# A change to a kernel

A Trainium2 kernel in raw Bass. Each change is traced through the code before it is run; then its result is given, and at the end why.

## The inputs

From the reference program:

~~~python
D_MODEL = 1024
BATCH = 1
SEQ = 256
DEPTH = 2
D_POOL = D_MODEL // 2
POOL_WINDOWS = (2, 4, 8, 16)
N_POOL_GROUPS = len(POOL_WINDOWS)
POOL_GROUP = D_POOL // N_POOL_GROUPS
D_ATTN = D_MODEL // 2
HEAD_DIM = 64
N_HEADS = D_ATTN // HEAD_DIM
DILATED_PATTERNS = ((128, 1), (512, 4), (2048, 16))
Q_BLOCK = 128
D_IN = D_POOL + 3 * D_ATTN
D_FF = 2816
N_EXPERTS = 8
TOP_K = 2
D_FF_EXPERT = 3584
EPS = 1e-6
N_DENSE = (DEPTH + 1) // 2
N_MOE = DEPTH // 2
D_MIX = D_MODEL
N_HEADS_A = 4
N_HEADS_B = 4
N_HEADS_C = D_MIX // HEAD_DIM - N_HEADS_A - N_HEADS_B
ROPE_DIM = HEAD_DIM // 4
ROPE_THETA = 500000.0
MOBA_BLOCK = 256
MOBA_TOPK = 3
DSA_TOPK = 256
IDX_HEADS = 8
IDX_DIM = 64
N_MOD = 9
RMS_EPS = 1e-6
NEG = -1e30
D_IN_2 = sum(SPLIT_SIZES)
_drawn_inputs = setup_inputs
def setup_inputs(seed=0):
    out = dict(first_inputs(seed))
    for name, value in second_inputs(seed + 1).items():
        if name != "x":
            out[name + "_2"] = value
    return out
def setup_inputs(seed=0):
    import zlib
    import numpy as np
    out = dict(_drawn_inputs(seed))
    spreads = {}
    factors = {'b_ada_2': 2.671, 'norm_g_2': 2.771, 'qk_g_2': 8.0, 'out_g_2': 4.263}
    for name, (base, spread) in spreads.items():
        noise = np.random.default_rng([zlib.crc32(name.encode()), seed]).standard_normal(out[name].shape)
        drawn = base * np.exp(spread * noise) if base else spread * noise
        out[name] = __import__('jax').numpy.asarray(drawn.astype(out[name].dtype))
    for name, factor in factors.items():
        out[name] = (out[name] * factor).astype(out[name].dtype)
    return out
~~~

## The kernel

This version passes the check below. Parts that the changes do not touch are left out, as marked.

~~~python
from contextlib import ExitStack
import concourse.bass as bass
import numpy as np
from concourse import mybir
P = 128
T = 256
D = 1024
KB = D // P
TT = T // P
D_FF = 2816
D_FFX = 3584
NE = 8
# ... lines 13 to 24 left out
CAP = 96
# ... lines 26 to 37 left out
F_ORDER = (8, 9, 10, 11, 12, 0, 1, 2, 3, 4, 5, 6, 7, 13, 17, 14, 18, 15, 19, 16, 20)
# ... lines 39 to 42 left out
FX = D_FFX // P
# ... lines 44 to 47 left out
STREAM = [IN1, OUTP, FF, IN1, OUTP, NE * FX] + [FF, IN2, OUTP, FF] * 2
STARTS = [sum(STREAM[:i]) for i in range(len(STREAM) + 1)]
# ... lines 50 to 52 left out
MOE_STAGE = 5
# ... lines 54 to 81 left out
def build(nc, x_in, wstream, astream, crow, wpool, wrouter, vectors, consts, out):
# ... lines 83 to 88 left out
    with ctx:
        def sb(name, shape, dtype=fp32):
            return ctx.enter_context(nc.sbuf_tensor(name, shape, dtype))
        def sem(name):
            return ctx.enter_context(nc.semaphore(name))
# ... lines 94 to 96 left out
        xT = sb("xT", [P, KB, T])
        hT = sb("hT", [P, KB, T])
# ... lines 99 to 127 left out
        hid_hi = sb("hid_hi", [P, 2, T], fp32r)
        hid_lo = sb("hid_lo", [P, 2, T], fp32r)
# ... lines 130 to 142 left out
        ye = pT[:, :, :, :].rearrange("p a t c -> p (a t c)")
        wd_hi, wd_lo = (a.rearrange("p (b d) t -> p b (d t)", b=2) for a in (a_hi, a_lo))
# ... lines 145 to 156 left out
        both = sb("both", [P, 3 * KB + 1])
# ... lines 158 to 169 left out
        ps = ctx.enter_context(nc.psum_tensor("ps", [P, 8, 512], fp32))
# ... lines 171 to 176 left out
        tile_used = sem("tile_used")
# ... lines 178 to 195 left out
        final_sq = sem("final_sq")
# ... lines 197 to 201 left out
        pair_ready = sem("pair_ready")
# ... lines 203 to 248 left out
        ye_out = sem("ye_out")
# ... lines 250 to 265 left out
        xsilu_ready = sem("xsilu_ready")
        xmul_ready = sem("xmul_ready")
        xturn_ready = sem("xturn_ready")
        xhid_hi = sem("xhid_hi")
# ... lines 270 to 275 stand in the diff
        sg_wide = sem("sg_wide")
        raw_wide = sem("raw_wide")
        hid_wide = sem("hid_wide")
        diag_wide = sem("diag_wide")
# ... lines 280 to 318 left out
        def moe_tile(n):
            return (STARTS[MOE_STAGE] + n) % NS, 16 * ((STARTS[MOE_STAGE] + n) // NS + 1)
        GATHER, MIX, TURN_BACK, TURN = (20, 23), 18, (23, 25), 14
        PIECE = 16
        PIECES = CAP // PIECE
# ... lines 324 to 356 left out
        def tile_half(stage, i, h):
            w = 2 * D if stage in IN_STAGE[:2] and i >= IN1_F else TILE
# ... lines 359 to 382 left out
        def weigh_bank(pair):
            return ps[:, (3, 4, 5, 3)[pair], 0:T]
        def o_sum_bank(j):
            return 2 if j < 4 else 6
        def o_root_of(j):
            return o_sq[j] if j < 2 else sq[:, j + 2:j + 3, :]
        def last_bank(j):
            return 2 * ((NE - 1 + j // 2) % 2) + j % 2
        def index_bank(i):
            return 4 + i % 4
        def head_part(n, half):
            if HEADS[n] in FFN_STAGE:
                return slice(half * D, (half + 1) * D)
            cut = UP if n else TILE // 2
            return slice(half * cut, cut + half * (TILE - cut))
# ... lines 398 to 405 left out
        for stage in Y_STAGE:
            if stage == MOE_STAGE:
# ... lines 408 to 415 left out
        def _(sp):
            first_tile = {}
            def tile(i, a, b):
                at, c = divmod(i - STARTS[MOE_STAGE], FX)
                if not 0 < at < NE - 1:
                    return wstream[i, :, a:b]
                if at not in first_tile:
                    if at == 1:
                        sp.wait_ge(order_ready, 1)
                    first_tile[at] = nc.sync.value_load(order[0:1, RANK[at]:RANK[at] + 1], min_val=STARTS[MOE_STAGE],
                                                        max_val=STARTS[MOE_STAGE] + (NE - 1) * FX)
                return wstream[bass.ds(first_tile[at] + c, 1), :, a:b].rearrange("a p n -> p (a n)")
            def load(i, up, down):
# ... lines 429 to 431 left out
                if down:
                    sp.dma_start(ring[:, s, UP:TILE], tile(i, UP, TILE)).then_inc(down_in[s], 16)
            def up_free(i):
                stage = max(n for n in range(len(STREAM)) if STARTS[n] <= i)
                if stage == MOE_STAGE:
                    sp.wait_ge(up_used, i - STARTS[stage] + 1)
                elif stage in FFN_STAGE:
                    sp.wait_ge(split_ready, 2 * SPLITS[stage] + up_part(i - STARTS[stage]) + 1)
                else:
                    sp.wait_ge(tile_used, i + 1)
            sp.dma_start(vec[:, :], vectors).then_inc(x_loaded, 16)
            sp.dma_start(xT[:, :, :], x_in).then_inc(x_loaded, 16)
# ... lines 444 to 449 left out
            first, after_moe = STARTS[MOE_STAGE] + NS, STARTS[MOE_STAGE] + NE * FX
# ... lines 451 to 455 left out
            for i in range(NS, N_TILES):
# ... lines 457 to 460 left out
                sp.wait_ge(tile_used, i - NS + 1)
                load(i, False, True)
            for a, b in ((0, 6), (6, KB)):
                sp.wait_ge(x_ready, KB * 10 + b)
                sp.dma_start(out[:, a:b, :], xT[:, a:b, :]).then_inc(stored, 16)
            sp.wait_ge(stored, 32)
        @block.gpsimd
        def _(pool):
            nc.gpsimd.memset(ones[:, :], 1.0).then_inc(const_set, 1)
            nc.gpsimd.memset(win[0][:, :, 0:16], 0.0).then_inc(const_set, 1)
            nc.gpsimd.memset(win[1][:, :, 0:16], 0.0).then_inc(const_set, 1)
            nc.gpsimd.memset(upad[:, :, 0:16], 0.0).then_inc(const_set, 1)
            pool.wait_ge(const_set, 4)
# ... lines 474 to 482 stand in the diff
            def ada_first(g):
                at = g * ADA_PER
                for i in range(ADA_SLOTS):
                    if at:
                        pool.wait_ge(ada_used, at)
                    pool.dma_start(ada_w[:, i, :], astream[at + i]).then_inc(ada_in[i], 16)
# ... lines 489 to 519 left out
            def zero_slots():
                nc.gpsimd.memset(zeros, 0.0).then_inc(zero_set, 1)
                pool.wait_ge(zero_set, 1)
                for e in range(1, NE):
                    pool.dma_start(slot_rows[e * CAP:(e + 1) * CAP, :], zeros[0:CAP, :]).then_inc(zero_rows, 16)
                pool.dma_start(slot_out[(NE - 1) * CAP:NE * CAP, :], zeros[0:CAP, :]).then_inc(zero_rows, 16)
            def zero_outputs():
                pool.wait_ge(zero_rows, 16 * NE)
                pool.dma_start(slot_out[0:(NE - 1) * CAP, :], slot_rows[CAP:NE * CAP, :]).then_inc(zero_outs, 16)
# ... lines 529 to 548 left out
            row()
            ada_first(0)
# ... lines 551 to 553 left out
            ada_rest(0)
            norm(2)
            windows(1)
            norm(3)
# ... lines 558 to 569 stand in the diff
            pool.wait_ge(as_ready, KB * (SPLIT_INPUTS.index("c2") + 1))
            row()
            ada_first(2)
            norm(7)
            ada_rest(2)
            ada_first(3)
# ... lines 576 to 581 left out
        def _(act):
# ... lines 583 to 585 left out
            def head(n, half, unused=True):
                stage, at = HEADS[n], head_part(n, half)
                q = SPLITS[stage]
                act.wait_ge(tile_in[STARTS[stage] % NS], 16 * (STARTS[stage] // NS + 1))
                if at.stop > UP:
                    act.wait_ge(down_in[STARTS[stage] % NS], 16 * (STARTS[stage] // NS + 1))
                if q >= 2 and unused:
                    act.wait_ge(split_used, q - 1)
                nc.scalar.activation(w_hi[:, q % 2, at], ring[:, STARTS[stage] % NS, at], ACT.Copy)\
                    .then_inc(head_hi, 1)
# ... lines 596 to 598 left out
            def norm(n):
# ... lines 600 to 602 left out
                if n in HEADS and n and not early and n != 5:
                    head(n, 0)
                    head(n, 1)
                if n == 5:
                    act.wait_ge(both_roots, 1)
                for k in range(KB):
                    if n:
                        act.wait_ge(x_ready, KB * (n - 1 - (n == 5)) + k + 1)
                    nc.scalar.activation(sq[:, k, :], xT[:, k, :], ACT.Square,
                                         scale=both[:, KB + k:KB + k + 1] if n == 5 else D ** -0.5)\
                        .then_inc(sq_ready, 1)
                if early and HEADS[n] not in FFN_STAGE:
                    head(n, 1)
                if n in SECOND_AT:
                    second(n, 0).then_inc(second_hi, 1)
                if n == 0:
                    head(n, 0)
                if n == 3:
                    act.wait_ge(split_used, SPLITS[MOE_STAGE])
# ... lines 622 to 630 left out
                if n in HEADS:
                    if n == 0:
                        head(n, 1)
                    act.sem_inc(hi_ready, 1 if HEADS[n] in FFN_STAGE else 2)
                if n < 3:
                    split_input(f"n{n}", hT, h_ready, KB * n)
                elif n >= 5:
                    for k in range(KB):
                        act.wait_ge(normed, KB * (n - 5) + k + 1)
                        if k == 0:
                            act.wait_ge(mod_done, MOD_BATCH[n])
                        shift = mod[:, (n - 5) // 3, 3 * ((n - 5) % 3) * KB + k:
# ... lines 643 to 650 stand in the diff
                        second(n, 1).then_inc(hi_ready, 1)
                    else:
                        hi_tile(stage, 1)
            def second(n, half):
                stage, at = HEADS[n], slice(half * D, (half + 1) * D)
                r, q = (STARTS[stage] + 1) % NS, (SPLITS[stage] + 1) % 2
                act.wait_ge(split_used, SPLITS[stage])
                act.wait_ge(tile_in[r], 16 * ((STARTS[stage] + 1) // NS + 1))
                return nc.scalar.activation(w_hi[:, q, at], ring[:, r, at], ACT.Copy)
            def split_input(name, src, ready, before):
                for k in range(KB):
                    act.wait_ge(ready, before + k + 1)
                    nc.scalar.activation(a_hi[:, k, :], src[:, k, :], ACT.Copy).then_inc(ah_ready, 1)
            def hi(stage, i, a, b):
                act.wait_ge(tile_in[(STARTS[stage] + i) % NS], 16 * ((STARTS[stage] + i) // NS + 1))
                if b >= UP:
                    act.wait_ge(down_in[(STARTS[stage] + i) % NS], 16 * ((STARTS[stage] + i) // NS + 1))
                q = SPLITS[stage] + i
                nc.scalar.activation(w_hi[:, q % 2, a:b], ring[:, (STARTS[stage] + i) % NS, a:b], ACT.Copy)\
# ... lines 670 to 682 left out
            def in_copies(m, first=0, end=None):
                stage = IN_STAGE[m]
                for n, (i, kind, at, last) in list(enumerate(UNITS[m // 2]))[first:end]:
                    bank = unit_bank(m, n)
                    wait_unit(act, m, n)
                    if kind == "v":
                        cols, (v, tt) = IN_COLS[m // 2], at
                        a, b = sum(cols[:v]), sum(cols[:v + 1])
                        nc.scalar.activation(vtok[:, tt, a:b], ps[:, bank, 0:b - a], ACT.Copy)\
                            .then_inc(in_copied, 1)
                    else:
# ... lines 694 to 699 left out
                        nc.scalar.activation(dst, ps[:, bank, 0:T], ACT.Copy, scale=scale).then_inc(in_copied, 1)
# ... lines 701 to 703 left out
            def key_squares(m):
                act.wait_ge(in_copied, UNITS_BEFORE[m] + 15)
                nc.scalar.activation(hT[:, :, :], proj[:, 0:8, :], ACT.Square)\
                    .then_inc(qsq_ready, 1)
            def key_root(m):
                for g in range(2):
                    dst = hT[:, 4 * g:4 * g + 4, :]
# ... lines 711 to 737 left out
            def copy_turned(u):
# ... lines 739 to 751 left out
                nc.scalar.activation(dst, src, ACT.Copy).then_inc(pt_copied, 1)
            def pair_squares(m, b):
                act.wait_ge(o_copied, 4 * m + b - 2)
                nc.scalar.activation(proj[:, 12:14, :] if b == 4 else sq[:, 0:2, :], cat[:, b:b + 2, :],
                                     ACT.Square).then_inc(csq_ready, 1)
            def pooled(m):
                for j in range(2):
                    act.wait_ge(z_ready, 2 * m + j + 1)
                    nc.scalar.activation(cat[:, 2 * j:2 * j + 2, :],
                                         ps[:, 6 + j, :].rearrange("p (b t) -> p b t", b=2),
                                         ACT.Copy).then_inc(z_copied, 1)
                act.wait_ge(z_copied, 2 * (m + 1))
                nc.scalar.activation(sq[:, 0:4, :], cat[:, 0:4, :], ACT.Square).then_inc(csq_ready, 1)
# ... lines 765 to 775 left out
            def cat_hi(m, part):
                for k in part:
                    act.wait_ge(cat_ready, KB * m + k + 1)
                    nc.scalar.activation(a_hi[:, k, :], cat[:, k, :], ACT.Copy).then_inc(ah_ready, 1)
# ... lines 780 to 832 left out
            def copy_sticks(m, pair):
                act.wait_ge(co_ready, 4 * (m - 2) + pair + 1)
                nc.scalar.activation(sq[:, 4 + pair, :], weigh_bank(pair), ACT.Square).then_inc(co_squares, 1)
                nc.scalar.activation(cat[:, 4 + pair, :], weigh_bank(pair), ACT.Copy).then_inc(co_copied, 1)
# ... lines 837 to 895 left out
            def ffn(f, n):
                base, stage = chunks_before(f), FFN_STAGE[f]
                q0, i0 = SPLITS[stage], STARTS[stage]
                def chunk(c, r=0, last=False):
# ... lines 900 to 918 left out
                    nc.scalar.activation(sm[:, c % 2::2, :], gu[:, :, T:2 * T], ACT.Copy).then_inc(gu_copied, 1)
# ... lines 920 to 934 left out
            def up_hi_half(n, r, half):
                s, n_in = moe_tile(n)
                act.wait_ge(tile_in[s], r * (16 * FX // NS) + n_in)
                nc.scalar.activation(up_hi[:, n % 2, half * D:(half + 1) * D], ring[:, s, half * D:(half + 1) * D],
                                     ACT.Copy).then_inc(xup_hi, 1)
            def up_hi_whole(n):
                s, n_in = moe_tile(n)
                act.wait_ge(tile_in[s], n_in)
                nc.scalar.activation(up_hi[:, n % 2, :], ring[:, s, 0:UP], ACT.Copy).then_inc(xup_hi, 1)
            def down_hi(n, r):
                s, n_in = moe_tile(n)
                act.wait_ge(down_in[s], r * (16 * FX // NS) + n_in)
                nc.scalar.activation(wd_hi[:, n % 2, :], ring[:, s, UP:TILE], ACT.Copy).then_inc(xdown_hi, 1)
# ... lines 948 to 951 left out
            def moe_wide():
                for _ in range(ROWS_OUT[NE - 1] // 16):
                    act.sem_inc(ye_out, 16)
# ... lines 955 to 964 left out
            def tokens(n_e, r, half, bank):
                act.wait_ge(xg_ready, r * 2 + (2 * n_e + half + 1))
                nc.scalar.activation(he_hi[:, n_e % 2, 4 * half:4 * half + 4, 0:CAP],
                                     ps[:, bank, 0:4 * CAP].rearrange("p (k c) -> p k c", k=4), ACT.Copy)\
                    .then_inc(xg_hi, 1)
            def moe_fast():
                def rows_hi(n):
                    act.wait_ge(xturn_ready, n + 3)
                    w = FEW if n // FX in FEW_AT else CAP
                    nc.scalar.activation(hid_hi[:, n % 2, 0:w], ps[:, 6, 0:w], ACT.Copy).then_inc(xhid_hi, 1)
                def expert(n_e, r, last=False):
                    for c in range(FX):
# ... lines 977 to 979 left out
                        nc.scalar.activation(sg[0:CAP, n % 2, 0:P], ps[0:CAP, 4 + n % 2, 0:P], ACT.Silu)\
# ... lines 981 to 988 left out
                        elif c == FX - 2:
                            head(5, 0)
                            head(5, 1)
                        if n:
                            act.wait_ge(xdown_done, r * FX + (n + 1))
                            down_hi(n, r)
                        if n_e and 1 <= c < 3:
                            act.wait_ge(xdown_done, r * FX + (n_e * FX + 2))
                            if n_e > 1 and c == 1:
                                act.wait_ge(ye_out, ROWS_OUT[n_e - 1])
                            w = FEW if n_e - 1 in FEW_AT else CAP
                            nc.scalar.activation(ye[0:w, (c - 1) * 512:c * 512],
                                                 ps[0:w, 2 * ((n_e - 1) % 2) + c - 1, :], ACT.Copy)\
                                .then_inc(ye_top if n_e - 1 in FEW_AT else ye_ready, 1)
                        if n_e and 3 <= c < 3 + pieces(n_e - 1):
                            if c == 3:
                                act.wait_ge(ye_ready, 2 * n_e)
                                act.wait_ge(zero_outs, 16)
                            a = PIECE * (c - 3)
                            act.dma_start(slot_out[RANK[n_e - 1] * CAP + a:RANK[n_e - 1] * CAP + a + PIECE, :],
                                          ye[a:a + PIECE, :]).then_inc(ye_out, 16)
                        if not last and 12 <= c < 12 + pieces(n_e + 1):
# ... lines 1011 to 1015 left out
                            act.dma_start(rows[a:a + PIECE, :],
                                          slot_rows[RANK[n_e + 1] * CAP + a:RANK[n_e + 1] * CAP + a + PIECE, :])\
# ... lines 1018 to 1021 left out
                        if n_e == 0 and c == TURN + 1:
                            act.wait_ge(gp_ready, 1)
                            nc.scalar.activation(scatter[0:CAP, :], ps[0:CAP, 7, 0:T], ACT.Copy).then_inc(gp_copied, 1)
                expert(0, 0)
                for n_e in range(1, NE - 1):
                    expert(n_e, 0)
# ... lines 1028 to 1036 stand in the diff
                act.wait_ge(wide_ready, 1)
                is_wide = nc.scalar.value_load(wide[0:1, 0:1], min_val=0, max_val=1)
                with nc.scalar.If(is_wide == 0):
                    moe_fast()
# ... lines 1041 to 1050 left out
            for i in range(4):
                act.wait_ge(ht_ready, i + 1)
                nc.scalar.activation(htok[:, i // 2, (i % 2) * 512:(i % 2 + 1) * 512], ps[:, 4 + i % 2, :],
                                     ACT.Copy).then_inc(ht_copied, 1)
# ... lines 1055 to 1066 left out
        def _(dve):
            dve.wait_ge(x_loaded, 16 * 2)
            dve.wait_ge(const_set, 4)
            def head(n, half):
                at = head_part(n, half)
                r, q = STARTS[HEADS[n]] % NS, SPLITS[HEADS[n]] % 2
                dve.wait_ge(head_hi, 2 * HEAD_AT[n] + half + 1)
                nc.vector.tensor_tensor(w_lo[:, q, at], ring[:, r, at], w_hi[:, q, at], ALU.subtract)\
                    .then_inc(head_lo, 1)
            def norm(n):
# ... lines 1077 to 1081 left out
                if n in (2, 6, 9):
                    head(n, 1)
                if n in SECOND_AT:
# ... lines 1085 to 1087 left out
                    nc.vector.tensor_tensor(w_lo[:, q, 0:D], ring[:, (STARTS[stage] + 1) % NS, 0:D],
                                            w_hi[:, q, 0:D], ALU.subtract).then_inc(second_lo, 1)
                if n == 0:
                    head(0, 0)
# ... lines 1092 to 1127 left out
                if n in HEADS:
                    stage = HEADS[n]
                    dve.wait_ge(head_lo, 2 * HEAD_AT[n] + 2)
                    if stage in FFN_STAGE:
                        dve.sem_inc(split_ready, 1)
                        lo(stage, 1, D, UP, 2 * SPLITS[stage] + 1, False)
                    else:
                        dve.sem_inc(split_ready, 2)
                        dve.sem_inc(tile_used, 1)
                        lo_tiles(stage, [1])
            def lo(stage, i, a, b, n, free):
# ... lines 1139 to 1142 left out
                if free:
                    dve.wait_ge(split_ready, n + 1)
                    dve.sem_inc(tile_used, 1)
# ... lines 1146 to 1163 left out
            def masked(u, mask):
                nk, buf, at = P * (u % 2 + 1), sm2[u % 2], 16 * (u % 2)
                bank = 0 if u < 8 else 4
# ... lines 1167 to 1238 left out
            def mixer2(m):
                l = m - 2
                tiles = STREAM[IN_STAGE[m]]
                def qk_scaled(blocks):
                    for b in blocks:
                        dve.wait_ge(root_ready, 2 * l + b // 4 + 1)
                        nc.vector.scalar_tensor_tensor(proj[:, b, :], proj[:, b, :],
                                                       qkg[:, 4 * l + b // 2:4 * l + b // 2 + 1],
                                                       hT[:, b, :], ALU.mult, ALU.mult).then_inc(qk_ready, 1)
# ... lines 1248 to 1389 left out
            def ffn(f, n):
# ... lines 1391 to 1397 left out
                def chunk(c, r=0, last=False, blocks=()):
# ... lines 1399 to 1415 left out
                    dve.sem_inc(tile_used, 1)
# ... lines 1417 to 1429 left out
                    nc.vector.tensor_copy(hid_hi[:, b, :], hid[:, b, :]).then_inc(hid_top, 1)
# ... lines 1431 to 1481 left out
            def moe_wide():
# ... lines 1483 to 1488 left out
                dve.sem_inc(hid_wide, 2)
                dve.sem_inc(y_added, 1)
                with nc.vector.Fori(0, NE) as e:
# ... lines 1492 to 1497 left out
                    with nc.vector.Fori(0, FX // NS) as r:
                        for j in range(NS):
                            c, b = e * FX + r * NS + j, j % 2
                            dve.wait_ge(sg_wide, c + 1)
                            dve.wait_ge(tile_used, c + (STARTS[MOE_STAGE] - 1))
# ... lines 1503 to 1505 left out
                            dve.sem_inc(up_used, 1)
# ... lines 1507 to 1510 left out
                    dve.wait_ge(tile_used, e * FX + (STARTS[MOE_STAGE] + FX))
# ... lines 1512 to 1517 left out
                head(5, 0)
                head(5, 1)
                dve.wait_ge(y_added, 4 * NE + 1)
                dve.sem_inc(x_ready, KB)
            def tokens(n_e, r, half, bank):
                dve.wait_ge(xg_hi, r * 2 + (2 * n_e + half + 1))
                at = slice(4 * half, 4 * half + 4)
                nc.vector.tensor_tensor(he_lo[:, n_e % 2, at, 0:CAP],
                                        ps[:, bank, 0:4 * CAP].rearrange("p (k c) -> p k c", k=4),
                                        he_hi[:, n_e % 2, at, 0:CAP], ALU.subtract).then_inc(xg_lo, 1)
            def moe_fast():
                dve.wait_ge(xdown_first, 1)
                dve.wait_ge(xup_first, 2)
                dve.sem_inc(up_used, 2)
                dve.sem_inc(tile_used, 1)
                def spot(e, tt):
                    nc.vector.tensor_scalar(gplace[:, tt, 0:CAP], C("slots"), rt[:, 1, tt, e:e + 1],
# ... lines 1535 to 1544 left out
                def add(i, half, bank):
                    dve.wait_ge(ys_ready, 2 * i + half + 1)
                    x4 = xT[:, 4 * half:4 * half + 4, :]
                    dve.wait_ge(ys_added, 2 * i + half + 1)
                    nc.vector.tensor_tensor(x4, x4, ps[:, bank:bank + 2, :].rearrange("p b (h t) -> p (b h) t", h=2),
                                            ALU.add).then_inc(ys_added, 1)
                def rows_lo(n):
                    dve.wait_ge(xhid_hi, n + 1)
                    if n // FX in FEW_AT:
                        rest, w = hid_hi[:, n % 2, FEW:2 * FEW], FEW
                    else:
                        rest, w = hid_lo[:, n % 2, 0:CAP], CAP
                    nc.vector.tensor_tensor(rest, ps[:, 6, 0:w], hid_hi[:, n % 2, 0:w],
                                            ALU.subtract).then_inc(xhid_lo, 1)
                def expert(n_e, r, last=False):
                    for c in range(FX):
# ... lines 1561 to 1563 left out
                        nc.vector.tensor_tensor(hid[0:CAP, n % 2, 0:P], sg[0:CAP, n % 2, 0:P], ps[0:CAP, 4 + n % 2, P:2 * P],
# ... lines 1565 to 1567 left out
                        if n > 1:
                            down_lo(n - 1, r, tile_used)
                        if n == 0:
                            up_lo_half(2, 0, 0)
                            up_lo_half(2, 0, 1)
                        elif not (last and c >= FX - 2):
# ... lines 1574 to 1580 stand in the diff
                            if not last and c == GATHER[half] + 1:
                                tokens(n_e + 1, r, half, 7)
                        if n_e - 1 in FEW_AT and 1 <= c < 3:
                            cols = slice((c - 1) * 512, c * 512)
                            dve.wait_ge(ye_top, 2 * FEW_AT.index(n_e - 1) + c)
                            nc.vector.tensor_tensor(ye[0:FEW, cols], ye[0:FEW, cols],
                                                    ps[FEW:2 * FEW, 2 * ((n_e - 1) % 2) + c - 1, :],
                                                    ALU.add).then_inc(ye_ready, 1)
# ... lines 1589 to 1600 left out
                    expert(n_e, 0)
                expert(NE - 1, 0, last=True)
                rows_lo(NE * FX - 1)
                down_lo(NE * FX - 1, 0, tile_used)
# ... lines 1605 to 1610 stand in the diff
                    x2 = xT[:, 2 * j:2 * j + 2, :]
                    nc.vector.tensor_tensor(x2, x2, ps[:, last_bank(j), :].rearrange("p (h t) -> p h t", h=2), ALU.add)\
                        .then_inc(x_ready, 2)
            def moe():
                dve.sem_inc(xmul_ready, 2)
                dve.sem_inc(xhid_lo, 2)
                dve.sem_inc(ys_added, 1)
# ... lines 1618 to 1628 left out
            def router():
# ... lines 1630 to 1655 left out
                for tt in range(TT):
                    nc.vector.tensor_scalar(place[:, tt, 0:CAP], C("slots"), rt[:, 1, tt, 0:1],
# ... lines 1658 to 1668 left out
                nc.vector.scalar_tensor_tensor(wide[:, :], m1[:, 0, :], CAP + 0.5, ranks[:, 2, 1:2],
# ... lines 1670 to 1674 left out
            def in_order(part, identity=False):
# ... lines 1676 to 1685 left out
                if part == 2:
                    after(dve, "dve", nc.vector.tensor_reduce(key, versus[:, :, :], AX, ALU.add))
                    nc.vector.tensor_scalar(order[:, :], C("turn_of") if identity else key, float(FX),
                                            float(STARTS[MOE_STAGE]), ALU.mult, ALU.add).then_inc(order_ready, 1)
# ... lines 1690 to 1717 left out
            def modulation(g):
# ... lines 1719 to 1735 left out
                dve.sem_inc(mod_done, 1)
# ... lines 1737 to 1762 left out
        def _(pe):
            mm = nc.tensor.matmul
            pe.wait_ge(const_set, 4)
            for _ in range(WARM):
                mm(ps[:, 7, 0:P], ones[:, :], ones[:, :], start=True, stop=True)
            pe.wait_ge(x_loaded, 16 * 2)
            def mm3(o, stationary, moving, start, stop):
                mm(o, stationary[0], moving[0], start=start, stop=False, skip_group_check=True)
                mm(o, stationary[0], moving[1], start=False, stop=False, skip_group_check=True)
                return mm(o, stationary[1], moving[0], start=False, stop=stop, skip_group_check=True)
# ... lines 1773 to 1775 left out
            def wait_half(stage, i, k):
                if k % (KB // 2) == 0:
                    pe.wait_ge(split_ready, 2 * (SPLITS[stage] + i) + k // (KB // 2) + 1)
# ... lines 1779 to 1787 stand in the diff
                    ins = mm(SS[:, 0:T], ones[:, :], sq[:, k, :], start=k == 0, stop=k == KB - 1)
                ins.then_inc(ss_ready, 1)
                if n in HEADS:
                    for _ in range(6):
                        mm(ps[:, 7, 0:T], ones[:, :], xT[:, 0, :] if n == 0 else C("cos"), start=True, stop=True)
            def final_sum():
                for i in range(KB // 2):
                    pe.wait_ge(final_pairs, i + 1)
                    ins = mm(ps[:, FINAL_BANK, 0:T], ones[:, :], hT[:, 2 * i, :], start=i == 0, stop=i == KB // 2 - 1)
# ... lines 1797 to 1804 left out
            def inproj(m, n):
# ... lines 1806 to 1817 left out
                for n, (i, kind, at, last) in enumerate(UNITS[m // 2]):
                    if i:
                        bank = unit_bank(m, n)
                        pe.wait_ge(in_copied, bank_free(m, n))
                        b = (at - FB * (at // FB)) if kind == "f" else at[1]
                        for k in range(KB):
                            if b == 0:
                                wait_half(stage, i, k)
                            if kind == "f":
                                a = k * COLS + b * P
                                ins = mm3(ps[:, bank, 0:T], parts(stage, i, a, a + P),
                                          (a_hi[:, k, :], a_lo[:, k, :]), k == 0, k == KB - 1)
                            else:
# ... lines 1831 to 1833 left out
                                ins = mm3(ps[:, bank, 0:cols], (a_hi[:, k, tokens], a_lo[:, k, tokens]),
# ... lines 1835 to 1925 left out
            def outproj1(m):
                stage, u = IN_STAGE[m] + 1, 4 * m
                def blocks(i, p):
# ... lines 1929 to 1982 left out
            def scores(u, tt, qb, kb):
                nk, bank = P * (tt + 1), 0 if u < 8 else 4
# ... lines 1985 to 2000 left out
            def values(u, tt, v0):
# ... lines 2002 to 2006 left out
                bank = 4 + u % 2 if u < 8 else 3
# ... lines 2008 to 2107 left out
            def ffn(f, n, norm_n):
                base, stage = chunks_before(f), FFN_STAGE[f]
                q0 = SPLITS[stage]
                def up(c, r=0):
# ... lines 2112 to 2115 left out
                    for k, g in [(k, g) for k in range(KB) for g in range(2)] if c < 2 else \
# ... lines 2117 to 2125 left out
                        bank = gu_bank(c) + g
                        mm(ps[:, bank, :], hi, a_parts[:, :, k, :], start=k == 0, stop=k == KB - 1,
                           skip_group_check=True)
                        ins = mm(ps[:, bank, 0:T], lo, a_hi[:, k, :], start=False, stop=k == KB - 1,
                                 skip_group_check=True)
                    ins.then_inc(gu_ready, 1)
                def down(c, r=0):
                    pe.wait_ge(hid_ready, r + (base + c + 1))
                    pe.wait_ge(split_ready, r * 2 + (2 * q0 + down_part(c, n) + 1))
                    for d in range(KB):
                        at = UP + d * P
                        ins = mm3(Y[:, d, :], parts(stage, c, at, at + P),
                                  (hid_hi[:, c % 2, :], hid_lo[:, c % 2, :]),
                                  c == 0 and d % 2 == 0, c == n - 1)
                        if c == n - 1 and d < KB - 1:
                            ins.then_inc(y_done, 1)
                    ins.then_inc(split_used, 1)
# ... lines 2143 to 2157 left out
            def router():
# ... lines 2159 to 2177 left out
                mm(ps[:, 7, NE:3 * NE], ones[:, :], m0.unsqueeze(1).broadcast_to([P, 2, NE]), start=False, stop=False,
                   skip_group_check=True)
# ... lines 2180 to 2183 left out
            def moe_wide():
# ... lines 2185 to 2195 left out
                def down(j, c, n_in, first=False):
                    s, b = (t0 + j) % NS, j % 2
                    pe.wait_ge(down_in[s], n_in)
                    pe.wait_ge(hid_wide, c + 3)
                    w = ring[:, s, UP:].rearrange("p (d f) -> p d f", d=KB)
                    for d in range(KB):
                        ins = mm(Y[:, d, :], w[:, d, :], hid[:, b, :], start=first and d % 2 == 0,
                                 stop=False, skip_group_check=True)
                    ins.then_inc(tile_used, 1)
                with nc.tensor.Fori(0, NE) as e:
                    pe.wait_ge(diag_wide, e + 1)
                    for tt in range(TT):
                        ins = mm(ps[:, 6, tt * P:(tt + 1) * P], ones[:, :], diag[:, tt * P:(tt + 1) * P],
# ... lines 2209 to 2213 left out
                    for c in range(NS):
                        up(c, *at(c))
                        if c:
                            down(c - 1, *at(c - 1), first=c == 1)
                    with nc.tensor.Fori(0, FX // NS - 1) as r:
                        for j in range(NS):
# ... lines 2220 to 2222 left out
                            down(NS + j - 1, r * NS + n, r * 16 + n_in)
                    down(FX - 1, *at(FX - 1))
            def gather(half, bank):
                for k in range(4 * half, 4 * half + 4):
                    for tt in range(TT):
                        ins = mm(ps[:, bank, (k % 4) * CAP:(k % 4 + 1) * CAP], htok[:, tt, k * P:(k + 1) * P],
                                 place[:, tt, 0:CAP], start=tt == 0, stop=tt == TT - 1)
                ins.then_inc(xg_ready, 1)
            def moe_fast():
                def turn(n, r):
                    pe.wait_ge(xmul_ready, r * FX + (n + 3))
                    pe.wait_ge(xhid_lo, r * FX + (n + 2))
                    nc.tensor.transpose(ps[:, 6, 0:CAP], hid[0:CAP, n % 2, 0:P], C("ident")[0:CAP, 0:CAP]).then_inc(xturn_ready, 1)
                def up(n, r):
                    b, n_e = n % 2, n // FX
                    pe.wait_ge(xmul_ready, r * FX + (n + 1))
                    for k in range(KB):
# ... lines 2240 to 2252 left out
                        ins = mm3(ps[0:CAP, 4 + b, 0:T], (he_hi[:, n_e % 2, k, 0:CAP], he_lo[:, n_e % 2, k, 0:CAP]),
                                  (up_hi[:, b, at], up_lo[:, b, at]), k == 0, k == KB - 1)
                    ins.then_inc(xup_done, 1)
                def down(n, r):
                    b, c, bank = n % 2, n % FX, 2 * (n // FX % 2)
                    pe.wait_ge(xhid_lo, r * FX + (n + 3))
                    pe.wait_ge(tile_used, r * FX + (STARTS[MOE_STAGE] + n + 1))
                    if n // FX in FEW_AT:
                        rows, products = 2 * FEW, ((hid_hi, wd_hi), (hid_hi, wd_lo))
                    else:
                        rows, products = CAP, ((hid_hi, wd_hi), (hid_hi, wd_lo), (hid_lo, wd_hi))
                    for i, (h, w) in enumerate(products):
                        for half in range(2):
                            ins = mm(ps[0:rows, bank + half, :], h[:, b, 0:rows], w[:, b, half * D // 2:(half + 1) * D // 2],
# ... lines 2267 to 2272 stand in the diff
                                                  rows[0:CAP, k * P:(k + 1) * P], C("ident")[0:CAP, 0:CAP])
                    ins.then_inc(xg_ready, 1)
                def turn_back(half, bank):
                    for d in range(4 * half, 4 * half + 4):
                        for tt in range(TT):
                            at = (d % 2) * T + tt * P
                            ins = nc.tensor.transpose(ps[:, bank + d % 4 // 2, at:at + P],
                                                      ytok[:, tt, 0, d * P:(d + 1) * P], C("ident"))
# ... lines 2281 to 2286 stand in the diff
                            ins.then_inc(ys_ready, 1)
                def expert(n_e, r, last=False):
                    for c in range(FX):
# ... lines 2290 to 2293 left out
                        if n_e > 1 and c == 1:
                            pe.wait_ge(ye_ready, 2 * (n_e - 1))
                        if n:
                            down(n - 1, r)
                        for half in range(2):
                            if last and c == TURN_BACK[half]:
                                pe.wait_ge(mixed_ready, TT)
                                pe.wait_ge(ye_ready, 2 * n_e)
# ... lines 2302 to 2312 left out
                        if n_e == 0 and c == TURN:
                            pe.wait_ge(gplace_ready, TT)
                            pe.wait_ge(xg_lo, 2)
                            for tt in range(TT):
                                ins = nc.tensor.transpose(ps[0:CAP, 7, tt * P:(tt + 1) * P],
                                                          gplace[:, tt, 0:CAP], C("ident"))
                            ins.then_inc(gp_ready, 1)
                pe.sem_inc(xdown_done, 2)
                pe.sem_inc(xturn_ready, 2)
                up(0, 0)
                expert(0, 0)
# ... lines 2324 to 2331 stand in the diff
                pe.wait_ge(place_ready, TT)
                gather(0, 6)
                pe.wait_ge(wide_ready, 1)
                gather(1, 7)
# ... lines 2336 to 2361 left out
def _value_tiles(w):
    n = w.shape[1] // 256
    t = w.reshape(KB, P, n, 256).transpose(2, 1, 0, 3).reshape(n, P, 2 * D)
    return np.concatenate([t, np.zeros((n, P, TILE - 2 * D), np.float32)], axis=2)
def _ffn_tiles(wg, wu, wd):
    n = wg.shape[1] // P
    gu = np.stack([w.reshape(KB, P, n, P).transpose(2, 1, 0, 3) for w in (wg, wu)], axis=3)
    return np.concatenate([gu.reshape(n, P, 2 * D), wd.reshape(n, P, D)], axis=2)
# ... lines 2370 to 2414 left out
def kernel(**inputs):
# ... lines 2416 to 2434 left out
    for l in range(2):
# ... lines 2436 to 2438 left out
        blocks = np.split(np.concatenate([qa, ka, qb, kb, qi, ki, ki, qc, kc], axis=1), len(F_ORDER), axis=1)
        blocks = [blocks[b] for b in F_ORDER]
# ... lines 2441 to 2473 left out
~~~

## The check

Each version is built for the chip and then run in the instruction-level simulator with its race detector on. The run must end, and the outputs must be finite and agree with the reference within bounds. A version can fail by a data race, a semaphore race, a deadlock, NaN or inf, wrong values, a read of memory that it has not written, or a refusal by the build. The simulator fills memory that was never written with NaN and refuses most reads of bytes that still belong to an earlier tile. The race detector takes semaphore waits and drains, with what follows from them, as order. Queue order serves between TensorE's matmuls and transposes, except in the row-tile case below; on another engine it does not order a compute instruction's write after an earlier compute instruction's read, whatever the distance. It also counts as data races, when nothing orders them, two engines on one PSUM bank and 32-partition quadrant, reads included; two matmuls from different row tiles of one tiling mode into one bank and quadrant; and two Pool instructions in which different Q7 cores both read or both write the same 16 partitions, the cores being counted from each operand's start partition. A wait on an engine's compute instruction covers its earlier compute instructions. Most reads of SBUF or PSUM bytes last written under another tensor's name are refused, padding included.

## Change 1, to the kernel above

~~~diff
--- before.py
+++ after.py
@@ -270,6 +270,8 @@
         xhid_lo = sem("xhid_lo")
         xdown_done = sem("xdown_done")
         ye_ready = sem("ye_ready")
+        xhalf_done = sem("xhalf_done")
+        ye_half = sem("ye_half")
         ys_ready = sem("ys_ready")
         ys_added = sem("ys_added")
         gu_wide = sem("gu_wide")
@@ -474,9 +476,7 @@
             def row():
                 pool.dma_start(silu_row, crow).then_inc(crow_in, 16)
             def norm(n):
-                if n == 5:
-                    pool.sem_inc(pair_ready, 3)
-                for i in range(0 if n == 5 else 3):
+                for i in range(3):
                     pool.wait_ge(sq_ready, KB * norm_at(n) + 2 * i + 2)
                     nc.gpsimd.tensor_tensor(sq[:, 2 * i, :], sq[:, 2 * i, :], sq[:, 2 * i + 1, :], ALU.add)\
                         .then_inc(pair_ready, 1)
@@ -558,12 +558,14 @@
             token_rows()
             norm(5)
             pool.wait_ge(x_ready, KB * 4)
-            row()
-            ada_first(1)
             for i in range(KB // 2):
+                for k in (2 * i, 2 * i + 1):
+                    nc.gpsimd.tensor_tensor(hT[:, k, :], xT[:, k, :], xT[:, k, :], ALU.mult).then_inc(final_sq, 1)
                 pool.wait_ge(final_sq, 2 * i + 2)
                 nc.gpsimd.tensor_tensor(hT[:, 2 * i, :], hT[:, 2 * i, :], hT[:, 2 * i + 1, :], ALU.add)\
                     .then_inc(final_pairs, 1)
+            row()
+            ada_first(1)
             ada_rest(1)
             norm(6)
             ropes(2)
@@ -643,8 +645,6 @@
                                     3 * ((n - 5) % 3) * KB + k + 1]
                         nc.scalar.activation(a_hi[:, k, :], sq[:, k, :], ACT.Identity, bias=shift)\
                             .then_inc(ah_ready, 1)
-                        if n == 5:
-                            nc.scalar.activation(hT[:, k, :], xT[:, k, :], ACT.Square).then_inc(final_sq, 1)
                 if n in HEADS:
                     stage = HEADS[n]
                     if stage in FFN_STAGE:
@@ -1028,9 +1028,9 @@
                 expert(NE - 1, 0, last=True)
                 rows_hi(NE * FX - 1)
                 nc.scalar.preload_act_table_set("natural_log_exp_and_others")
-                act.wait_ge(xdown_done, NE * FX + 2)
+                act.wait_ge(xhalf_done, 1)
                 act.wait_ge(ye_out, ROWS_OUT[NE - 1])
-                nc.scalar.activation(ye[0:CAP, 0:512], ps[0:CAP, 2 * ((NE - 1) % 2), :], ACT.Copy).then_inc(ye_ready, 1)
+                nc.scalar.activation(ye[0:CAP, 0:512], ps[0:CAP, 2 * ((NE - 1) % 2), :], ACT.Copy).then_inc(ye_half, 1)
             def moe():
                 tokens(0, 0, 0, 6)
                 tokens(0, 0, 1, 7)
@@ -1574,7 +1574,6 @@
                             up_lo_whole(n + 2)
                         elif c == FX - 2:
                             head(5, 0)
-                            head(5, 1)
                         for half in range(2):
                             if last and c == TURN_BACK[half] + 1:
                                 add(0, half, 2 * ((n_e - 1) % 2))
@@ -1605,6 +1604,7 @@
                 dve.wait_ge(xdown_done, NE * FX + 2)
                 dve.wait_ge(ye_out, ROWS_OUT[NE - 1])
                 nc.vector.tensor_copy(ye[0:CAP, 512:1024], ps[0:CAP, 2 * ((NE - 1) % 2) + 1, :]).then_inc(ye_ready, 1)
+                head(5, 1)
                 dve.wait_ge(ys_added, 3)
                 for j in range(KB // 2):
                     dve.wait_ge(ys_ready, j + 3)
@@ -1779,9 +1779,8 @@
             def wait_input(name, k):
                 pe.wait_ge(as_ready, KB * SPLIT_INPUTS.index(name) + k + 1)
             def norm(n):
-                blocks = range(KB) if n == 5 else (0, 2, 6, 4, 7)
-                for k in blocks:
-                    if k < 6 and n != 5:
+                for k in (0, 2, 6, 4, 7):
+                    if k < 6:
                         pe.wait_ge(pair_ready, 3 * norm_at(n) + k // 2 + 1)
                     else:
                         pe.wait_ge(sq_ready, KB * norm_at(n) + k + 1)
@@ -2267,6 +2266,18 @@
                                      start=c == 0 and i == 0, stop=c == FX - 1 and i == len(products) - 1,
                                      skip_group_check=True)
                     ins.then_inc(xdown_done, 1)
+                def down_last(n):
+                    b, bank = n % 2, 2 * (n // FX % 2)
+                    def product(h, w, half, stop):
+                        return mm(ps[0:CAP, bank + half, :], h[:, b, 0:CAP], w[:, b, half * D // 2:(half + 1) * D // 2],
+                                  start=False, stop=stop, skip_group_check=True)
+                    pe.wait_ge(xhid_lo, n + 3)
+                    for half in range(2):
+                        product(hid_hi, wd_hi, half, False)
+                        product(hid_lo, wd_hi, half, False)
+                    pe.wait_ge(tile_used, STARTS[MOE_STAGE] + n + 1)
+                    product(hid_hi, wd_lo, 0, True).then_inc(xhalf_done, 1)
+                    product(hid_hi, wd_lo, 1, True).then_inc(xdown_done, 1)
                 def turn_rows(n_e, half):
                     for k in range(4 * half, 4 * half + 4):
                         ins = nc.tensor.transpose(ps[:, 7, (k % 4) * CAP:(k % 4 + 1) * CAP],
@@ -2281,6 +2292,8 @@
                     ins.then_inc(ys_ready, 1)
                 def scatter_last():
                     for d in range(KB):
+                        if d == KB // 2:
+                            pe.wait_ge(ye_ready, 2 * NE - 1)
                         ins = mm(ps[:, last_bank(d // 2), (d % 2) * T:(d % 2 + 1) * T], ye[0:CAP, d * P:(d + 1) * P],
                                  scatter[0:CAP, :], start=d % 2 == 0, stop=True, skip_group_check=True)
                         if d % 2:
@@ -2324,8 +2337,8 @@
                 for n_e in range(1, NE - 1):
                     expert(n_e, 0)
                 expert(NE - 1, 0, last=True)
-                down(NE * FX - 1, 0)
-                pe.wait_ge(ye_ready, 2 * NE)
+                down_last(NE * FX - 1)
+                pe.wait_ge(ye_half, 1)
                 pe.wait_ge(ys_added, 3)
                 scatter_last()
             def moe():
~~~

### Trace

1. The diff, in order.
- New semaphores `xhalf_done` and `ye_half`.
- Pool `norm(n)`: the `n == 5` shortcut (`sem_inc(pair_ready, 3)`) goes; three pair adds on `sq` run for every n.
- Pool, after `norm(5)`: squares `xT` into `hT` itself, incrementing `final_sq`; `row()` and `ada_first(1)` move behind the pair loop.
- ACT `norm(5)`: the `hT` Square that incremented `final_sq` goes.
- ACT tail of `moe_fast`: waits `xhalf_done` instead of `xdown_done`; its copy of the first half of `ye` increments `ye_half` instead of `ye_ready`.
- DVE: `head(5, 1)` moves from c == FX - 2 to after the last `ye` copy.
- PE `norm`: blocks (0, 2, 6, 4, 7) for every n.
- PE: new `down_last`, a wait inside `scatter_last` at d == 4, and a tail that waits `ye_half` 1 instead of `ye_ready` 2*NE.

2. Pair adds for norm 5. Pool now waits `sq_ready` at `KB * norm_at(n) + 2 * i + 2` and adds blocks 1, 3, 5 into 0, 2, 4. Three increments replace the `sem_inc` of 3, so later `pair_ready` thresholds keep their values. PE sums 0, 2, 6, 4, 7, which is every block once, with start at 0 and stop at 7. PE's wait on `pair_ready` orders the matmul reads after the adds. This closes.

3. Squares on Pool. Per trip i, the writes are `hT[:, 2i]` and `hT[:, 2i+1]`, with `final_sq` reaching 2, 4, 6, 8; the waits are 2i+2 = 2, 4, 6, 8, and the add then reads both.
- `xT` is complete, since `pool.wait_ge(x_ready, KB * 4)` stands just before the loop.
- All operands start at partition 0 in SBUF, so each Q7 core keeps its own 16 partitions, and GpSimd supports the elementwise op.
- Could DVE's norm 5 use `hT` as scratch at that moment? The body of DVE `norm` is left out. The printed ACT line reads `sq` for n >= 5, and nothing printed shows `hT` in use there. Nothing is found.

4. Does moving `row()` and `ada_first(1)` later block anything? The loop ahead of them waits only on `x_ready` and on Pool's own `final_sq`. `norm(5)` waits for ACT squares, which need the MoE output and `both_roots`. The maker of `both_roots` is left out. In the old order `ada_rest(1)` already stood behind squares that ACT issued after its `mod_done` wait in norm 5, so that wait cannot depend on `ada_rest(1)`. No cycle is visible.

5. `down_last(223)`: FX = 28, NE*FX - 1 = 223, so b = 1 and 223 // 28 = 7, giving bank = 2 * (7 % 2) = 2. Half 0 goes to bank 2 and half 1 to bank 3. The first wait is `xhid_lo` 226: 2 from `dve.sem_inc(xhid_lo, 2)` plus 224 `rows_lo`. It is met.
Is `wd_hi` ready before the `tile_used` wait? ACT issues `down_hi(223)` in c = 27, ahead of `rows_hi(NE * FX - 1)`. DVE `rows_lo` waits that copy's `xhid_hi`, and that wait covers ACT's earlier compute instructions. So `wd_hi` is ordered.
`wd_lo` is read only after `tile_used` at STARTS + 224, the same threshold as in `down`. The six products are the old three per half, all with start=False, so they add to the open accumulation. This closes.

6. ACT's early copy. The last matmul into bank 2 increments `xhalf_done` to 1; ACT waits 1 and reads `ps[0:CAP, 2, :]`. Meanwhile PE's next matmul writes bank 3. The Trainium skill's PSUM page says that different banks may be accessed at once. Bank 2 is settled. The old `ye` bytes are free by `act.wait_ge(ye_out, ROWS_OUT[NE - 1])`.

7. `ye_ready` counts. Experts 0 to 6 give 2 each, 14 in all; PE waits `2 * n_e` = 14 inside the last expert. The DVE copy of `ye[0:CAP, 512:1024]` brings 15 = 2*NE - 1, the new threshold at d == 4. `ye_half` has one increment and one wait. The counts agree, with no ambiguous increment in the printed lines.

8. `scatter_last` by hand. Operand: `ye[0:CAP, d*128:(d+1)*128]`. d = 0 to 3 reads columns 0 to 511, ACT's half, covered by `ye_half`. d = 4 to 7 reads columns 512 to 1023, DVE's half, covered by `ye_ready` 15. The operand reads are right.
Destination: `last_bank(d // 2)` with `2 * ((NE - 1 + j // 2) % 2) + j % 2`:
- d = 0, 1: j = 0, 2 * (7 % 2) + 0 = bank 2.
- d = 2, 3: j = 1, 2 * (7 % 2) + 1 = bank 3.
- d = 4, 5: j = 2, 2 * (8 % 2) + 0 = bank 0.
- d = 6, 7: j = 3, bank 1.

9. Who still uses banks 2 and 3 then? Bank 2 was read by ACT's copy, finished at `ye_half`. Bank 3 is read by DVE: `nc.vector.tensor_copy(ye[0:CAP, 512:1024], ps[0:CAP, 2 * ((NE - 1) % 2) + 1, :])`, that is `ps[0:96, 3, :]`. Its completion is `ye_ready` 15, and PE waits for that only when `d == KB // 2`, after d = 2 and d = 3 have been issued into bank 3. Those write `ps[:, 3, 0:256]` and `ps[:, 3, 256:512]` on all partitions.

10. Does another wait order PE's d = 2 after the DVE copy?
- `pe.wait_ge(ye_half, 1)`: ACT's copy, which itself waited `xhalf_done` and `ye_out`; neither follows the DVE copy.
- `pe.wait_ge(ys_added, 3)`: `moe()` gives 1, and `add(0, half, ...)` brings 2 and 3 at c = TURN_BACK[half] + 1, which is 24 and 26 of the last expert. In DVE order both are ahead of `rows_lo(223)` and so ahead of the copy.
- `tile_used` for `down_lo(223)`: also ahead of the copy.
- Backwards, DVE's copy waits `xdown_done` 226, which orders it after `down_last` only.

So d = 2 and the DVE copy are unordered on every schedule. Before the change, `pe.wait_ge(ye_ready, 2 * NE)` covered both copies. The two accesses share bank 3 and quadrants 0 to 2, and the PSUM page warns that a TensorE write beside a VectorE read of one bank and quadrant is a collision that the hardware does not arbitrate. DVE may also read scattered sums instead of expert 7's output.

11. `head(5, 1)` on DVE, moved: it waits `head_hi`, which ACT raises at c == FX - 2, and it still precedes DVE's norm 5, where `head_lo` is awaited. Neither a hang nor a lost order appears.

12. Weighing. Counts and operand reads hold, and no cycle shows. One fault is certain: the second pair of scatter matmuls overwrites bank 3 with nothing ordering them after DVE's copy out of it. The `d == KB // 2` wait guards the `ye` columns but not the bank, which is reused from d = 2. The race detector should report PE's write against DVE's read in bank 3. Any wrong values would follow from the same race.

Verdict before the run: it fails with a data race (chance of passing: 4 in 100).

### Result

The version failed with a data race.

~~~text
PsumBankConflict: PSUM bank conflict (core 0): PE WRITE(ps) and the earlier DVE READ(ps) both use PSUM bank 3, partitions 0-31, and nothing orders them: the earlier instruction is DVE instruction #1338 and engine PE is only synchronized with DVE instructions through #1337.
Prior Instruction I-11890 : DVE TensorCopy wait:S[ye_out]>=576 out=[dt.float32@pT_set+512:[[1024, 96], [1, 512]]] in=[dt.float32@ps_set+1536:[[4096, 96], [1, 512]]]  update:S[ye_ready]++1
Current Instruction I-26033 :  PE Matmult out=[dt.float32@ps_set+1536:[[4096, 128], [1, 256]]] in=[dt.float32@proj_set+4608:[[5376, 96], [1, 256]], dt.float32@pT_set+256:[[1024, 96], [1, 128]]] start_tensor_calc=True stop_tensor_calc=True tile_size=(128, 128) tile_position=(0, 0) 
~~~

## Trying a fix

Steps 9 and 10 found this. DVE #1338 is the TensorCopy out of bank 3 that raises `ye_ready`; PE's Matmult reading `ye` columns from 256 is d = 2, before the wait at `d == KB // 2`. The first four blocks need banks that this copy does not read.

~~~diff
--- before.py
+++ after.py
@@ -390,5 +390,5 @@
             return o_sq[j] if j < 2 else sq[:, j + 2:j + 3, :]
         def last_bank(j):
-            return 2 * ((NE - 1 + j // 2) % 2) + j % 2
+            return 2 * ((NE - 1 + j) % 2) + j // 2
         def index_bank(i):
             return 4 + i % 4
~~~

Pairs 0 to 3 now use banks 2, 0, 3, 1. Bank 2 is free at `ye_half`, banks 0 and 1 at `ys_added` 3, and bank 3 is first written at d = 4, behind `ye_ready` 15. DVE's final adds call the same function, so writer and reader agree. The early half stays early. The risk is a fault behind this one, likeliest in Pool's new squares into `hT` against left-out lines of norm 5. Chance of passing: 78 in 100.

The patched version passed the check.

The pass confirms that the new bank order ends the conflict, on the simulator; the patched version was not run on a chip. It cures the fault, adds no wait and keeps the early half of the scatter. The forecast's risk in Pool's squares rested on left-out lines, and the run shows no fault there. A wait on `ye_ready` 15 before d = 2 would also do, but would hold back two more matmuls. No other place to mend shows.

## Why change 1 failed

The rule is the Trainium skill's PSUM page: a TensorE write and a VectorE read overlapping in one bank and quadrant collide and give wrong data. Before the change, `pe.wait_ge(ye_ready, 2 * NE)` covered both copies out of PSUM before the first scatter matmul. A chip is exposed whenever the two overlap; the failing version was not run on one.

The trace in hindsight. Steps 8 to 10 decided the verdict, and they hold. Recounted: `xdown_done` reaches 2 + 223 + 1 = 226, `xhid_lo` 2 + 224 = 226, and `ye_ready` 14 before the DVE copy and 15 after it.

Step 3 (DVE's use of `hT` in norm 5) and step 4 (the maker of `both_roots`) rested on left-out lines. The pass of the patched version, with only `last_bank` altered, settles both for the simulator.

To carry over. When one wait on two PSUM evacuations is split so that matmuls start after the first, check the destination bank and quadrants of every early matmul against the evacuation still running, as well as the operand columns that it reads.
